# Two-layer trunk: top-k sparse attention, spatial gating, seven-product Strassen FFNs

A Trainium2 kernel in Tile, and a series of changes to it. Each change is traced through the code, then its result is given.

The kernel runs two layers over 1024 tokens held as two chunks of 512 columns; layer 0 is attention with a top-256 index selection, layer 1 a gated spatial mixer, and each ends in an FFN. Most matmul operands are split into a high and a low part, ACT and VectorE or GpSimd form the parts, and three matmuls accumulate them in PSUM. The FFN computes its gate and up projections by seven block products: `combo` forms the weight side, `moving` the activation side, and `early` and `late` combine the products into `g_d`, which `wd` then projects. Buffers come from tagged pools: 4 KiB `pg` pages, `wrp` for staged weights, `wsp` for split weights, `tmp` for 2 KiB tiles, and two PSUM pools of four banks. Tile orders every reader and writer of a tile and gives out slots per tag in the order of first writes.

## The inputs

The reference program's inputs, by name, type and shape:

~~~text
x: float32 [1, 1024, 1024]
c: float32 [1, 1024]
mod_w: float32 [2, 1024, 6144]
mod_b: float32 [2, 6144]
norm_mix_g: float32 [2, 1024]
norm_ffn_g: float32 [2, 1024]
a_w_in: float32 [1, 1024, 1864]
a_g_kv: float32 [1, 256]
a_g_kidx: float32 [1, 64]
a_b_kidx: float32 [1, 64]
a_w_uk: float32 [1, 8, 128, 256]
a_w_uv: float32 [1, 8, 256, 128]
a_w_o: float32 [1, 1024, 1024]
b_w_in: float32 [1, 1024, 4096]
b_ln_g: float32 [1, 2048]
b_ln_b: float32 [1, 2048]
b_w_s: float32 [1, 8, 128, 128]
b_b_s: float32 [1, 8, 128]
b_w_out: float32 [1, 2048, 1024]
ffn_w_gate: float32 [2, 1024, 2816]
ffn_w_up: float32 [2, 1024, 2816]
ffn_w_down: float32 [2, 2816, 1024]
final_g: float32 [1024]
~~~

## The kernel

This version passes the check below.

~~~python
from contextlib import ExitStack
import concourse.bass as bass
import concourse.tile as tile
from concourse import mybir
from concourse.masks import make_identity
from concourse._compat import with_exitstack
F32 = mybir.dt.float32
F32R = mybir.dt.float32r
BF16 = mybir.dt.bfloat16
I32 = mybir.dt.int32
I16 = mybir.dt.int16
AF = mybir.ActivationFunctionType
ALU = mybir.AluOpType
PSUM = bass.MemoryType.PSUM
DRAM = bass.MemoryType.DRAM
P = 128
D = 1024
T = 1024
KT = 8
CW = 512
NH = 8
NB = 8
TOPK = 256
FT = 22
GE = 16
EPS = 1e-6
NEG = -3.0e38
ATT_SCALE = 128 ** -0.5
IDX_SCALE = (8 ** -0.5) * (64 ** -0.5)
VSTEP = (1, 2)
SKEW = 2
G_MIX = (2, 8, 4)
G_FFN = (4, 3, 4)
G_OT = 6
G_ST = 2
V_MODB, V_NMIX, V_NFFN, V_FIN, V_GKV, V_LNG, V_LNB, V_N = 0, 96, 112, 128, 136, 138, 154, 170
@with_exitstack
def trunk(ctx, tc, xT, c, modT, vec, kgb, w_idx, w_a, wuk, wuv, wo, wg, wu, wd,
          bwu, bwv, bwo, bws, bbs, outT):
    nc = tc.nc
    PE, DVE, ACT, POOL, SP = nc.tensor, nc.vector, nc.scalar, nc.gpsimd, nc.sync
    cst = ctx.enter_context(tc.tile_pool(name="cst", bufs=1))
    pg = ctx.enter_context(tc.tile_pool(name="pg", bufs=37))
    sm = ctx.enter_context(tc.tile_pool(name="sm", bufs=4))
    psa = ctx.enter_context(tc.tile_pool(name="psa", bufs=4, space=PSUM))
    psb = ctx.enter_context(tc.tile_pool(name="psb", bufs=4, space=PSUM))
    drm = ctx.enter_context(tc.tile_pool(name="drm", bufs=1, space=DRAM))
    grp = ExitStack()
    def group(nwr, nws, nt, tag="t2"):
        nonlocal wrp, wsp, tmp, in_ffn
        grp.close()
        in_ffn = (nwr, nws, nt) == G_FFN
        wrp = grp.enter_context(tc.tile_pool(name="wrp", bufs=nwr))
        wsp = grp.enter_context(tc.tile_pool(name="wsp", bufs=nws))
        tmp = grp.enter_context(tc.tile_pool(name="tmp", bufs=nt))
    wrp = wsp = tmp = in_ffn = None
    group(2, 8, 4)
    def page(name, dt=F32):
        return pg.tile([P, 1024], dt, name=name, tag="pg")
    def t2(name, dt=F32):
        return tmp.tile([P, CW], dt, name=name, tag="t2")
    def pa(name):
        return psa.tile([P, CW], F32, name=name, tag="pa")
    def pb(name):
        return psb.tile([P, CW], F32, name=name, tag="pb")
    def hl(name):
        t = pg.tile([P, 2, CW], F32R, name=name, tag="pg")
        return t[:, 0, :], t[:, 1, :]
    def f(ap):
        return ap.bitcast(F32)
    def split_w(src, n, name, pool=None, eng=None, rpool=None):
        pl_, tag = pool or (wsp, "ws")
        rp, rtag = rpool or (wrp, "wr")
        r = rp.tile([P, 1024], F32, name=name + "r", tag=rtag)
        SP.dma_start(r[:, :n], src)
        h = pl_.tile([P, 1024], F32R, name=name + "h", tag=tag)
        l = pl_.tile([P, 1024], F32R, name=name + "l", tag=tag)
        ACT.copy(h[:, :n], r[:, :n])
        (eng or DVE).tensor_sub(l[:, :n], r[:, :n], f(h[:, :n]))
        return h, l
    def kslices(hl, n, w=P):
        h, l = hl
        return [(h[:, k * w:(k + 1) * w], l[:, k * w:(k + 1) * w]) for k in range(n)]
    def mm3(ps, st, mv, first, last):
        sh, sl = st
        mh, ml = mv
        PE.matmul(ps, sh, mh, start=first, stop=False)
        PE.matmul(ps, sh, ml, start=False, stop=False)
        PE.matmul(ps, sl, mh, start=False, stop=last)
    def acc_mm(ps, sts, mvs):
        n = len(sts)
        for i in range(n):
            mm3(ps, sts[i], mvs[i], i == 0, i == n - 1)
    def evac(ps, hi, lo):
        ACT.copy(hi, ps)
        DVE.tensor_sub(lo, ps, f(hi))
    SUM_ENG = {1: POOL, 2: POOL, 5: DVE, 6: POOL, 7: POOL}
    LO_ENG = {1: DVE, 2: DVE, 3: DVE, 4: POOL, 5: DVE, 6: DVE, 7: POOL}
    ident = cst.tile([P, P], F32, name="ident")
    make_identity(nc, ident)
    ones = cst.tile([P, P], F32, name="ones")
    DVE.memset(ones, 1.0)
    V = cst.tile([P, V_N], F32, name="V")
    SP.dma_start(V, vec)
    cb = page("cb")
    SP.dma_start(cb, c.to_broadcast([P, D]))
    cact = page("cact")
    ACT.activation(cact, cb, AF.Silu)
    modv = [cst.tile([P, 48], F32, name=f"modv{l}") for l in range(2)]
    asc = [[cst.tile([P, KT], F32, name=f"asc{l}{s}") for s in range(2)] for l in range(2)]
    def mod_dot(l, j, m=None):
        if m is None:
            m = wrp.tile([P, 1024], F32, name="md", tag="wr")
        SP.dma_start(m, modT[l, j])
        dot = sm.tile([P, 1], F32, name="dot")
        DVE.scalar_tensor_tensor(m, m, 1.0, cact, op0=ALU.mult, op1=ALU.mult, accum_out=dot)
        DVE.tensor_add(modv[l][:, j:j + 1], dot, V[:, V_MODB + 48 * l + j:V_MODB + 48 * l + j + 1])
    def mod_a(l, s, k):
        gcol = (V_NFFN if s else V_NMIX) + 8 * l + k
        j = 24 * s + 8 + k
        DVE.scalar_tensor_tensor(asc[l][s][:, k:k + 1], modv[l][:, j:j + 1], 1.0, V[:, gcol:gcol + 1],
                                 op0=ALU.add, op1=ALU.mult)
    def rsqrt_small(v, n):
        s = sm.tile([P, 8], F32, name="rs_s")
        ACT.activation(s[:, :n], v, AF.Sqrt)
        y0 = sm.tile([P, 8], F32, name="rs_y0")
        DVE.reciprocal(y0[:, :n], s[:, :n])
        t = sm.tile([P, 8], F32, name="rs_t")
        DVE.tensor_mul(t[:, :n], y0[:, :n], y0[:, :n])
        DVE.scalar_tensor_tensor(t[:, :n], t[:, :n], -0.5, v, op0=ALU.mult, op1=ALU.mult)
        y = sm.tile([P, 8], F32, name="rs_y")
        DVE.scalar_tensor_tensor(y[:, :n], t[:, :n], 1.5, y0[:, :n], op0=ALU.add, op1=ALU.mult)
        return y
    def rstd_bcast(xs, n_feat, acc=None, sqs=None):
        st = pb("st")
        if acc is None:
            acc = (tmp.tile([P, CW], F32, name="acc", tag="ot", bufs=G_OT) if in_ffn else
                   tmp.tile([P, CW], F32, name="acc", tag="acc", bufs=1))
        for k, x in enumerate(xs):
            if k == 0:
                ACT.activation(acc, x, AF.Square)
            else:
                sq = sqs[k] if sqs else t2("sq")
                ACT.activation(sq, x, AF.Square)
                DVE.tensor_add(acc, acc, sq)
        v = sm.tile([P, 8], F32, name="var")
        for b in range(4):
            PE.matmul(st[:, b:b + 1], acc[:, b * P:(b + 1) * P], ones[:, 0:1], start=True, stop=True)
        DVE.tensor_scalar(v[:, :4], st[:, :4], 1.0 / n_feat, EPS, op0=ALU.mult, op1=ALU.add)
        y = rsqrt_small(v[:, :4], 4)
        dg = t2("dg")
        DVE.tensor_mul(dg.rearrange("p (b t) -> p b t", b=4), ident[:, None, :].to_broadcast([P, 4, P]),
                       y[:, :4, None].to_broadcast([P, 4, P]))
        rb = pb("rb")
        PE.matmul(rb, ones, dg, start=True, stop=True)
        return rb
    def norm_k(x, rb, a, sh, k):
        xr = t2("xr")
        DVE.tensor_mul(xr, x, rb)
        h = t2("hf")
        ACT.activation(h, xr, AF.Identity, scale=a[:, k:k + 1], bias=sh[:, k:k + 1])
        hi, lo = hl("h")
        ACT.copy(hi, h)
        (POOL if k % 2 else DVE).tensor_sub(lo, h, f(hi))
        return hi, lo
    def norm_chunk(xp, ch, a, sh):
        cs = slice(ch * CW, ch * CW + CW)
        rb = rstd_bcast([x[:, cs] for x in xp], D)
        return [norm_k(xp[k][:, cs], rb, a, sh, k) for k in range(KT)]
    x0 = [page("x0") for _ in range(KT)]
    for ch in range(2):
        for k in range(KT):
            SP.dma_start(x0[k][:, ch * CW:(ch + 1) * CW], xT[k, :, ch * CW:(ch + 1) * CW])
    rbs = page("rbs")
    acc0 = page("acc0")
    sq0 = [page("sq0") for _ in range(KT)]
    for ch in range(2):
        cs = slice(ch * CW, ch * CW + CW)
        ACT.copy(rbs[:, cs], rstd_bcast([x[:, cs] for x in x0], D, acc0[:, cs], [t[:, cs] for t in sq0]))
    def mod_first(k):
        mod_dot(0, 8 + k, page("md"))
        mod_dot(0, k, page("md"))
        mod_a(0, 0, k)
    mod_first(0)
    wis = kslices(split_w(w_idx, 8 * 72, "wi", pool=(pg, "pg"), rpool=(pg, "pg")), KT, 72)
    wqi = [kslices(split_w(w_a[10 + i], 1024, "wqi", eng=POOL, rpool=(pg, "pg")), KT) for i in range(4)]
    h0 = [[], []]
    kwp = [psa.tile([P, CW], F32, name="kw_ps", tag="pa") for _ in range(2)]
    qip = {(0, 0): pa("qi_ps"), (1, 0): pa("qi_ps")}
    for i in range(4):
        qip[i, 1] = pb("qi_ps")
    Q0 = 256
    def q_in(hlk, ch):
        return [t[:, Q0:] for t in hlk] if ch == 0 else hlk
    for k in range(KT):
        for ch in range(2):
            cs = slice(ch * CW, ch * CW + CW)
            h0[ch].append(norm_k(x0[k][:, cs], rbs[:, cs], asc[0][0], modv[0][:, 0:8], k))
        if k + 1 < KT:
            mod_first(k + 1)
        for ch in range(2):
            mm3(kwp[ch][:72], wis[k], h0[ch][k], k == 0, k == KT - 1)
        for (i, ch), p in qip.items():
            n = CW if ch else CW - Q0
            mm3(p[:, :n], wqi[i][k], q_in(h0[ch][k], ch), k == 0, k == KT - 1)
    kw = page("kw")
    for ch in range(2):
        DVE.tensor_copy(kw[:72, ch * CW:(ch + 1) * CW], kwp[ch][:72])
    qiA = [page("qiA", F32R) for _ in range(2)]
    qiB = [page("qiB", F32R) for _ in range(4)]
    def q_slot(h, ch):
        if ch == 0:
            return qiA[h // 4][:, (h % 4) * 256:(h % 4 + 1) * 256]
        return qiB[h // 2][:, (h % 2) * CW:(h % 2 + 1) * CW]
    def q_out(i, ch, p):
        n = CW if ch else CW - Q0
        q0, q1 = q_slot(2 * i, ch), q_slot(2 * i + 1, ch)
        ACT.copy(q0[0:64], p[0:64, :n])
        DVE.tensor_sub(q0[64:128], p[0:64, :n], f(q0[0:64]))
        ACT.copy(q1[64:128], p[64:128, :n])
        DVE.tensor_sub(q1[0:64], p[64:128, :n], f(q1[64:128]))
    for (i, ch), p in qip.items():
        q_out(i, ch, p)
    for i in range(2, 4):
        p = pa("qi_ps")
        acc_mm(p[:, :CW - Q0], wqi[i], [q_in(a, 0) for a in h0[0]])
        q_out(i, 0, p)
    wc = [kslices(split_w(w_a[8 + i], 1024, "wc", eng=POOL), KT) for i in range(2)]
    knat = page("knat")
    kn = knat[:, :NB * 72].rearrange("p (b d) -> p b d", b=NB)
    for ch in range(2):
        p = pb("kn_ps")
        for b in range(4):
            PE.transpose(p[:, b * 72:(b + 1) * 72], kw[:72, (ch * 4 + b) * P:(ch * 4 + b + 1) * P], ident[:72, :72])
        DVE.tensor_copy(knat[:, ch * 288:(ch + 1) * 288], p[:, :288])
    gb = cst.tile([P, 2, 64], F32, name="gb")
    SP.dma_start(gb, kgb.to_broadcast([P, 128]).rearrange("p (a d) -> p a d", a=2))
    mv = cst.tile([P, NB, 2], F32, name="mv")
    for b in range(NB):
        st6 = sm.tile([P, 6], F32, name="st6")
        DVE.bn_stats(st6, kn[:, b, 0:64])
        DVE.bn_aggr(mv[:, b, :], st6)
    kv_ = sm.tile([P, NB], F32, name="kvar")
    DVE.tensor_scalar(kv_, mv[:, :, 1], EPS, None, op0=ALU.add)
    kr = rsqrt_small(kv_, NB)
    kdup = page("kdup")
    kd = kdup.rearrange("p (b u d) -> p b u d", b=NB, u=2)
    for b in range(NB):
        DVE.tensor_scalar(kd[:, b, 0, :], kn[:, b, 0:64], mv[:, b, 0:1], kr[:, b:b + 1],
                          op0=ALU.subtract, op1=ALU.mult)
    DVE.tensor_mul(kd[:, :, 0, :], kd[:, :, 0, :], gb[:, 0:1, :].to_broadcast([P, NB, 64]))
    DVE.tensor_add(kd[:, :, 1, :], kd[:, :, 0, :], gb[:, 1:2, :].to_broadcast([P, NB, 64]))
    DVE.tensor_copy(kd[:, :, 0, :], kd[:, :, 1, :])
    aw = cst.tile([P, NB, 8], F32, name="aw")
    sg = cst.tile([P, NB, 8], F32, name="sg")
    DVE.tensor_scalar(sg, kn[:, :, 64:72], 0.0, 2.0, op0=ALU.is_ge, op1=ALU.mult)
    DVE.tensor_scalar(sg, sg, -1.0, None, op0=ALU.add)
    DVE.scalar_tensor_tensor(aw, kn[:, :, 64:72], IDX_SCALE, sg, op0=ALU.mult, op1=ALU.mult)
    kiH, kiL = page("kiH", F32R), page("kiL", F32R)
    for ch in range(2):
        p = pb("kT_ps")
        for b in range(4):
            PE.transpose(p[:, b * P:(b + 1) * P], kdup[:, (ch * 4 + b) * P:(ch * 4 + b + 1) * P], ident)
        evac(p, kiH[:, ch * CW:(ch + 1) * CW], kiL[:, ch * CW:(ch + 1) * CW])
    ckv = [(page("ch", F32R), page("cl", F32R)) for _ in range(2)]
    def ckv_chunk(ch):
        cs = slice(ch * CW, ch * CW + CW)
        craw = page("cr").rearrange("p (a t) -> p a t", a=2)
        for i in range(2):
            p = pb("c_ps")
            acc_mm(p, wc[i], h0[ch])
            ACT.copy(craw[:, i, :], p)
        rb = rstd_bcast([craw[:, i, :] for i in range(2)], 256)
        for i in range(2):
            cr = craw[:, i, :]
            DVE.scalar_tensor_tensor(cr, cr, V[:, V_GKV + i:V_GKV + i + 1], rb, op0=ALU.mult, op1=ALU.mult)
            ACT.copy(ckv[i][0][:, cs], cr)
            POOL.tensor_sub(ckv[i][1][:, cs], cr, f(ckv[i][0][:, cs]))
    ckv_chunk(0)
    blocks = list(range(2, NB))
    ng = len(blocks)
    groups = ((0, 1), (2, 3), (4, 5))
    sc, bias = {}, {}
    p24 = page("sc")
    sc[2], sc[4] = p24[:, :384], p24[:, 384:1024]
    for qb in (3, 5):
        sc[qb] = page("sc")[:, :(qb + 1) * P]
    for qb in (6, 7):
        sc[qb] = wsp.tile([P, 1024], F32, name="scw", tag="ws")[:, :(qb + 1) * P]
    for qbs in ((3, 2, 1, 0), (5, 4), (7, 6)):
        t = pg.tile([P, 2048], BF16, name="bias", tag="pg")
        o = 0
        for qb in qbs:
            bias[qb] = t[:, o:o + (qb + 1) * P]
            o += (qb + 1) * P
    for qb in range(2):
        n = (qb + 1) * P
        POOL.memset(bias[qb], 0.0)
        dgn = bias[qb][:, qb * P:n]
        POOL.affine_select(out=dgn, in_=dgn, compare_op=ALU.is_ge, fill=NEG, base=0,
                           pattern=[[-1, P]], channel_multiplier=1)
    def idx_scores(qb):
        n = (qb + 1) * P
        s_ = sc[qb]
        for s0 in range(0, n, CW):
            w = min(CW, n - s0)
            for h in range(8):
                p = pa("lg_ps")
                c0 = (qb - 4) * P if qb >= 4 else (qb - 2) * P
                q = q_slot(h, qb // 4)[:, c0:c0 + P]
                PE.matmul(p[:, :w], q, kiH[:, s0:s0 + w], start=True, stop=False)
                PE.matmul(p[:, :w], q, kiL[:, s0:s0 + w], start=False, stop=True)
                r = p
                ACT.activation(r[:, :w], p[:, :w], AF.Relu, scale=aw[:, qb, h:h + 1])
                if h == 0:
                    DVE.tensor_scalar(s_[:, s0:s0 + w], r[:, :w], sg[:, qb, 0:1], None, op0=ALU.mult)
                else:
                    DVE.scalar_tensor_tensor(s_[:, s0:s0 + w], r[:, :w], sg[:, qb, h:h + 1], s_[:, s0:s0 + w],
                                             op0=ALU.mult, op1=ALU.add)
        dgn = s_[:, qb * P:n]
        POOL.affine_select(out=dgn, in_=dgn, compare_op=ALU.is_ge, fill=NEG, base=0,
                           pattern=[[-1, P]], channel_multiplier=1)
    er = pg.tile([P, 2, 1024], BF16, name="er", tag="pg")
    cnt = cst.tile([P, ng], F32, name="cnt")
    sgn = cst.tile([P, ng], F32, name="sgn")
    nth = cst.tile([P, ng], F32, name="nth")
    cand = cst.tile([P, ng], I32, name="cand")
    rej = cst.tile([P, ng], I32, name="rej")
    need = cst.tile([P, ng], F32, name="need")
    lim = cst.tile([P, ng], F32, name="lim")
    for i, qb in enumerate(blocks):
        POOL.memset(lim[:, i:i + 1], float(2 * TOPK - (qb + 1) * P))
    def count_ge(i, th):
        DVE.tensor_scalar(bias[blocks[i]], sc[blocks[i]], th, None, op0=ALU.is_ge, op1=ALU.add,
                          accum_out=cnt[:, i:i + 1])
    def topk_high(g):
        gs = slice(g[0], g[-1] + 1)
        for i in g:
            count_ge(i, 0.0)
        DVE.tensor_scalar(cand[:, gs], cnt[:, gs], float(TOPK), -1.0, op0=ALU.is_lt, op1=ALU.mult)
        DVE.tensor_scalar(cand[:, gs], cand[:, gs], 1 << 30, None, op0=ALU.bitwise_xor)
        for bit in range(30, 15, -1):
            DVE.tensor_scalar(nth[:, gs], f(cand[:, gs]), -0.999999, -2.0 ** -125, op0=ALU.mult, op1=ALU.add)
            for i in g:
                hw = sc[blocks[i]].bitcast(BF16).rearrange("p (n u) -> p n u", u=2)[:, :, 1]
                ACT.activation(bias[blocks[i]], hw, AF.Sign, bias=nth[:, i:i + 1], scale=1.0,
                               accum_out=sgn[:, i:i + 1])
            DVE.tensor_tensor(rej[:, gs], sgn[:, gs], lim[:, gs], op=ALU.is_lt)
            DVE.tensor_scalar(rej[:, gs], rej[:, gs], float(1 << bit), None, op0=ALU.mult)
            DVE.scalar_tensor_tensor(cand[:, gs], rej[:, gs], 1 << (bit - 1), cand[:, gs],
                                     op0=ALU.bitwise_xor, op1=ALU.bitwise_xor)
    def topk_low(g):
        gs = slice(g[0], g[-1] + 1)
        for bit in range(15, -1, -1):
            for i in g:
                count_ge(i, f(cand[:, i:i + 1]))
            DVE.tensor_scalar(rej[:, gs], cnt[:, gs], float(TOPK), float(1 << bit), op0=ALU.is_lt, op1=ALU.mult)
            DVE.scalar_tensor_tensor(cand[:, gs], rej[:, gs], (1 << bit) >> 1, cand[:, gs],
                                     op0=ALU.bitwise_xor, op1=ALU.bitwise_xor)
        for i in g:
            qb = blocks[i]
            n = (qb + 1) * P
            th = f(cand[:, i:i + 1])
            e, rk = er[:, 0, :n], er[:, 1, :n].bitcast(I16)
            DVE.tensor_scalar(bias[qb], sc[qb], th, None, op0=ALU.is_gt, op1=ALU.add, accum_out=cnt[:, i:i + 1])
            DVE.tensor_scalar(need[:, i:i + 1], cnt[:, i:i + 1], -1.0, float(TOPK), op0=ALU.mult, op1=ALU.add)
            DVE.tensor_scalar(e, sc[qb], th, None, op0=ALU.is_equal)
            DVE.tensor_tensor_scan(rk, e, e, 0.0, op0=ALU.add, op1=ALU.bypass)
            DVE.scalar_tensor_tensor(e, rk, need[:, i:i + 1], e, op0=ALU.is_le, op1=ALU.mult)
            DVE.scalar_tensor_tensor(bias[qb], bias[qb], -1.0, e, op0=ALU.add, op1=ALU.add)
            ACT.activation(bias[qb], bias[qb], AF.Copy, scale=-NEG)
    q_d = drm.tile([NH, P, T], F32, name="q_d")
    o_d = drm.tile([NH, P, CW], F32, name="o_d")
    WQ = {}
    def q_load(h):
        if h < NH:
            WQ[h] = kslices(split_w(w_a[h], 1024, "wq", eng=POOL), KT)
    def q_proj(h):
        w = WQ[h]
        q = wsp.tile([P, 1024], F32, name="qT", tag="ws")
        for ch in range(2):
            p = pb("q_ps")
            acc_mm(p, w, h0[ch])
            ACT.copy(q[:, ch * CW:(ch + 1) * CW], p)
        SP.dma_start(q_d[h], q)
        q_load(h + 1)
    mod_q = [(0, j) for j in range(16, 48)] + [(1, j) for j in range(48)]
    def filler(n=3, pages=False):
        for _ in range(n):
            if mod_q:
                mod_dot(*mod_q.pop(0), page("md") if pages else None)
    q_load(0)
    for i in groups[0]:
        idx_scores(blocks[i])
    for i in groups[2]:
        idx_scores(blocks[i])
    ckv_chunk(1)
    for h in range(0, 1):
        q_proj(h)
    for i in groups[1]:
        idx_scores(blocks[i])
    for h in range(1, 8):
        q_proj(h)
    topk_high(groups[0])
    topk_high(groups[2])
    topk_low(groups[0])
    topk_high(groups[1])
    topk_low(groups[2])
    topk_low(groups[1])
    def split_pg(src, n, name):
        r = wrp.tile([P, 1024], F32, name=name + "r", tag="wr")
        SP.dma_start(r[:, :n], src)
        h, l = hl(name)
        ACT.copy(h[:, :n], r[:, :n])
        POOL.tensor_sub(l[:, :n], r[:, :n], f(h[:, :n]))
        return h, l
    K = [[None] * NH for _ in range(2)]
    VV = [[None] * 4 for _ in range(2)]
    def prep(h, ch):
        cs = slice(ch * CW, ch * CW + CW)
        hp = h // 2
        wk = kslices(split_pg(wuk[h], 256, "wk"), 2)
        K[ch][h] = kh, kl = hl("k")
        p = pa("k_ps")
        acc_mm(p, wk, [(a[:, cs], b[:, cs]) for a, b in ckv])
        evac(p, kh, kl)
        if h % 2 == 0:
            wv = kslices(split_pg(wuv[hp], 512, "wv"), 2, 256)
            VV[ch][hp] = vh, vl = page("vh", F32R), page("vl", F32R)
            for b2 in range(2):
                p = pa("v_ps")
                for s in range(2):
                    b = 4 * ch + 2 * b2 + s
                    acc_mm(p[:, s * 256:(s + 1) * 256],
                           [(hh[:, b * P:(b + 1) * P], ll[:, b * P:(b + 1) * P]) for hh, ll in ckv], wv)
                evac(p, vh[:, b2 * CW:(b2 + 1) * CW], vl[:, b2 * CW:(b2 + 1) * CW])
        q = t2("q")
        SP.dma_start(q, q_d[h, :, cs])
        qh, ql = hl("q")
        ACT.copy(qh, q)
        POOL.tensor_sub(ql, q, f(qh))
        return qh, ql
    def scores(h, ch, q, Sp):
        qh, ql = q
        for qs in range(4):
            qb = 4 * ch + qs
            n = (qb + 1) * P
            if n > CW or qs in (0, 3):
                S = wsp.tile([P, 1024], F32, name="S", tag="ws")
                off = 0
            else:
                off = qs * (qs + 1) // 2 * P
            S_ = S[:, off:off + n]
            Sp.append(S_)
            nm = sm.tile([P, 4], F32, name="nm")
            for ci, s0 in enumerate(range(0, n, CW)):
                w_ = min(CW, n - s0)
                kh, kl = K[ci][h]
                p = pa("s_ps")
                mm3(p[:, :w_], (qh[:, qs * P:(qs + 1) * P], ql[:, qs * P:(qs + 1) * P]),
                    (kh[:, :w_], kl[:, :w_]), True, True)
                DVE.tensor_tensor_reduce(S_[:, s0:s0 + w_], p[:, :w_], bias[qb][:, s0:s0 + w_], 1.0,
                                         (nm[:, 0:1] if ci else NEG), ALU.add, ALU.max,
                                         accum_out=nm[:, ci:ci + 1])
                lastc = ci
            DVE.tensor_scalar(nm[:, 2:3], nm[:, lastc:lastc + 1], -ATT_SCALE, None, op0=ALU.mult)
            den = sm.tile([P, 2], F32, name="den")
            ACT.activation(S_, S_, AF.Exp, bias=nm[:, 2:3], scale=ATT_SCALE, accum_out=den[:, 0:1])
            DVE.reciprocal(den[:, 1:2], den[:, 0:1])
            ACT.activation(S_, S_, AF.Copy, scale=den[:, 1:2])
            yield
    oB = []
    def values(h, ch, Sp):
        nsb = 4 * (ch + 1)
        po = pa("o_ps")
        for sb in range(nsb):
            q0 = max(0, sb - 4 * ch)
            p = pb("pt_ps")
            for qs in range(q0, 4):
                PE.transpose(p[:, qs * P:(qs + 1) * P], Sp[qs][:, sb * P:(sb + 1) * P], ident)
            c0 = q0 * P
            ph, pl = hl("pT")
            ACT.copy(ph[:, c0:], p[:, c0:])
            DVE.tensor_sub(pl[:, c0:], p[:, c0:], f(ph[:, c0:]))
            vo = (sb % 4) * 256 + (h % 2) * P
            vh, vl = VV[sb // 4][h // 2]
            mm3(po[:, c0:], (vh[:, vo:vo + P], vl[:, vo:vo + P]),
                (ph[:, c0:], pl[:, c0:]), sb == 0, sb == nsb - 1)
            yield
        if ch:
            oh, ol = hl("o")
            evac(po, oh, ol)
            oB.append((oh, ol))
        else:
            o = t2("o")
            ACT.copy(o, po)
            SP.dma_start(o_d[h], o)
    units = [(h, ch) for ch in range(2) for h in range(NH)]
    qs_ = {0: prep(*units[0])}
    Sps = {}
    def steps(g, n):
        for _ in range(n):
            next(g, None)
    for u in range(len(units) + 1):
        if u + 1 < len(units):
            qs_[u + 1] = prep(*units[u + 1])
        sg_ = vg_ = None
        if u < len(units):
            Sps[u] = []
            sg_ = scores(*units[u], qs_.pop(u), Sps[u])
        if u:
            vg_ = values(*units[u - 1], Sps.pop(u - 1))
        for _ in range(5):
            if vg_ is not None:
                steps(vg_, VSTEP[units[u - 1][1]])
            if sg_ is not None:
                steps(sg_, 1)
        if vg_ is not None:
            steps(vg_, 10)
        if u < len(units) and units[u][1]:
            filler(3)
    for k in range(KT):
        mod_a(0, 1, k)
    x1 = [page("x1") for _ in range(KT)]
    def residual(ps, xk, ch, gate, src=None):
        cs = slice(ch * CW, ch * CW + CW)
        DVE.scalar_tensor_tensor(xk[:, cs], ps, gate, (xk[:, cs] if src is None else src), op0=ALU.mult, op1=ALU.add)
    g_d = drm.tile([FT, P, T], F32, name="g_d")
    def ot(name):
        return tmp.tile([P, CW], F32, name=name, tag="ot", bufs=G_OT)
    def mv_new():
        return {"raw": [], **{j: [] for j in range(1, 8)}}
    def part(raw, op, other, k, eng):
        hi, lo = hl("mv")
        if op is None:
            s = raw
        else:
            s = tmp.tile([P, CW], F32, name="ms", tag="st", bufs=G_ST)
            eng.tensor_tensor(s, raw, other, op=op)
        ACT.copy(hi, s)
        (POOL if k % 2 else DVE).tensor_sub(lo, s, f(hi))
        return hi, lo
    def norm_raw(x, rb, a, sh, k, h):
        xr = t2("xr")
        DVE.tensor_mul(xr, x, rb)
        ACT.activation(h, xr, AF.Identity, scale=a[:, k:k + 1], bias=sh[:, k:k + 1])
    def moving(xp, ch, a, sh, B):
        cs = slice(ch * CW, ch * CW + CW)
        rb = rstd_bcast([x[:, cs] for x in xp], D)
        for k in range(4):
            if ch == 0:
                r = page("hA")
                r = r[:, :CW], r[:, CW:]
                B["raw"].append(r)
            else:
                r = t2("hb"), t2("hd")
            for i in range(2):
                norm_raw(xp[k + 4 * i][:, cs], rb, a, sh, k + 4 * i, r[i])
            if ch == 0:
                B[2].append(part(r[0], None, None, k, None))
                B[4].append(part(r[1], ALU.subtract, r[0], k, POOL))
            else:
                a_, c_ = B["raw"][k]
                b_, d_ = r
                B[3].append(part(b_, ALU.subtract, d_, k, DVE))
                B[5].append(part(d_, None, None, k + 1, None))
                B[1].append(part(a_, ALU.add, d_, k, DVE))
                B[6].append(part(a_, ALU.add, b_, k + 1, POOL))
                B[7].append(part(c_, ALU.add, d_, k, DVE))
    x_d = [drm.tile([KT, P, T], F32, name="x_d") for _ in range(2)]
    def x_save(x, ch):
        cs = slice(ch * CW, ch * CW + CW)
        for k in range(KT):
            SP.dma_start(x_d[0][k, :, cs], x[k][:, cs])
    def ffn(l, x, B, pieces, filler):
        H = CW
        nst = [0]
        def load(i):
            r = []
            for src in (wg, wu):
                t = wrp.tile([P, 1024], F32, name="wgu", tag="wr")
                SP.dma_start(t, src[l, i])
                r += [t[:, :H], t[:, H:]]
            return r
        def combo(r, j, i):
            a11, a12, a21, a22 = r
            o = {3: (a11, None, None), 4: (a22, None, None), 5: (a11, a12, ALU.add), 2: (a21, a22, ALU.add),
                 1: (a11, a22, ALU.add), 6: (a21, a11, ALU.subtract), 7: (a12, a22, ALU.subtract)}[j]
            nst[0] += 1
            if nst[0] % 3:
                t = pg.tile([P, 2, H], F32R, name="wst", tag="pg")
            else:
                t = wsp.tile([P, 2, H], F32R, name="wst", tag="ws")
            if o[1] is None:
                s = o[0]
            else:
                s = tmp.tile([P, H], F32, name="wsum", tag="st", bufs=G_ST)
                SUM_ENG[j].tensor_tensor(s, o[0], o[1], op=o[2])
            ACT.copy(t[:, 0], s)
            LO_ENG[j].tensor_sub(t[:, 1], s, f(t[:, 0]))
            return [(t[:, 0, k * P:(k + 1) * P], t[:, 1, k * P:(k + 1) * P]) for k in range(4)]
        def prod(ps, r, j, i):
            w = combo(r, j, i)
            for k in range(4):
                sh, sl = w[k]
                mh, ml = B[j][k]
                PE.matmul(ps, sh, mh, start=k == 0, stop=False)
                PE.matmul(ps, sh, ml, start=False, stop=False)
                PE.matmul(ps, sl, mh, start=False, stop=k == 3)
        def early(i, r):
            p4, p2 = pa("p4"), pa("p2")
            prod(p4, r, 4, i)
            v = ot("v")
            ACT.copy(v, p4)
            prod(p2, r, 2, i)
            uA = ot("uA")
            DVE.tensor_add(uA, v, p2)
            return uA, v, p2
        def late(i, r, e):
            p3 = pb("p3")
            prod(p3, r, 3, i)
            u = ot("u")
            ACT.copy(u, p3)
            p5 = pb("p5")
            prod(p5, r, 5, i)
            gB = ot("gB")
            DVE.tensor_add(gB, u, p5)
            ACT.activation(gB, gB, AF.Silu)
            if e is None:
                e = early(i, r)
            uA, v, n2 = e
            DVE.tensor_sub(u, u, n2)
            DVE.tensor_sub(v, v, p5)
            p1 = pb("p1")
            prod(p1, r, 1, i)
            DVE.tensor_add(u, u, p1)
            DVE.tensor_add(v, v, p1)
            p6 = pa("p6")
            prod(p6, r, 6, i)
            DVE.tensor_add(u, u, p6)
            DVE.tensor_mul(u, u, gB)
            SP.dma_start(g_d[i, :, CW:], u)
            p7 = pb("p7")
            prod(p7, r, 7, i)
            DVE.tensor_add(v, v, p7)
            ACT.activation(v, v, AF.Silu)
            DVE.tensor_mul(v, v, uA)
            SP.dma_start(g_d[i, :, :CW], v)
        es = [early(i, load(i)) for i in range(SKEW)]
        yield None
        for i in range(FT):
            late(i, load(i), es[i] if i < SKEW else None)
            filler()
        starts = [sum(pieces[:i]) for i in range(len(pieces))]
        def get(pi, i, ch):
            r = t2("ga")
            SP.dma_start(r, g_d[starts[pi] + i, :, ch * CW:(ch + 1) * CW])
            hi, lo = hl("act")
            ACT.copy(hi, r)
            (POOL if i % 2 else DVE).tensor_sub(lo, r, f(hi))
            return hi, lo
        act = {}
        todo = [(pi, i, ch) for pi, nf in enumerate(pieces) for ch in range(2) for i in range(nf)]
        def fetch(n):
            for _ in range(n):
                if todo:
                    k = todo.pop(0)
                    act[k] = get(*k)
        fetch(2 * pieces[0])
        x[:] = [page("x1") for _ in range(KT)]
        for k in range(KT):
            SP.dma_start(x[k], x_d[0][k])
        for pi, nf in enumerate(pieces):
            f0 = starts[pi]
            last = pi == len(pieces) - 1
            for chs in ([[0], [1]] if last else [[0, 1]]):
                for m in range(KT):
                    w = kslices(split_w(wd[l, m, :, f0 * P:(f0 + nf) * P], nf * P, "wd"), nf)
                    for ch in chs:
                        p = pa("d_ps")
                        acc_mm(p, w, [act[pi, i, ch] for i in range(nf)])
                        residual(p, x[m], ch, modv[l][:, 40 + m:41 + m])
                    if not last:
                        fetch(2)
                if last:
                    yield chs[0]
    PIECES = [6, 6, 5, 5]
    M0 = mv_new()
    for ch in range(2):
        if ch == 0:
            os_ = []
            for h in range(NH):
                o = t2("o")
                SP.dma_start(o, o_d[h])
                oh, ol = hl("o")
                ACT.copy(oh, o)
                POOL.tensor_sub(ol, o, f(oh))
                os_.append((oh, ol))
        else:
            os_ = oB
        for m in range(KT):
            w = kslices(split_w(wo[m], 1024, "wo", eng=POOL), KT)
            xs = t2("xs")
            SP.dma_start(xs, xT[m, :, ch * CW:(ch + 1) * CW])
            p = pa("y_ps")
            acc_mm(p, w, os_)
            residual(p, x1[m], ch, modv[0][:, 16 + m:17 + m], xs)
        if ch == 0:
            group(*G_FFN)
        else:
            F0 = ffn(0, x1, M0, PIECES, filler)
            next(F0)
        moving(x1, ch, asc[0][1], modv[0][:, 24:32], M0)
        x_save(x1, ch)
    h2 = [None, None]
    for ch in F0:
        if ch == 0:
            while mod_q:
                mod_dot(*mod_q.pop(0))
            for s in range(2):
                for k in range(KT):
                    mod_a(1, s, k)
        h2[ch] = norm_chunk(x1, ch, asc[1][0], modv[1][:, 0:8])
    group(*G_MIX)
    z_d = drm.tile([NB, P, 2 * D], F32, name="z_d")
    st = cst.tile([P, NB, 4, 6], F32, name="zst")
    for fc in range(4):
        wv = []
        for k2 in range(4):
            w = split_w(bwv[fc, k2], 1024, "wbv", pool=(pg, "pg") if fc % 2 else None)
            wv += kslices(w, 2, 512)
        for b in range(NB):
            p = pb("z_ps")
            o = (b % 4) * P
            acc_mm(p, [(hh[:, o:o + P], ll[:, o:o + P]) for hh, ll in h2[b // 4]], wv)
            z = t2("z")
            ACT.activation(z, p, AF.Gelu)
            DVE.bn_stats(st[:, b, fc, :], z)
            SP.dma_start(z_d[b, :, fc * CW:(fc + 1) * CW], z)
    zmv = cst.tile([P, NB, 2], F32, name="zmv")
    for b in range(NB):
        DVE.bn_aggr(zmv[:, b, :], st[:, b].rearrange("p a s -> p (a s)"))
    zv = sm.tile([P, NB], F32, name="zvar")
    DVE.tensor_scalar(zv, zmv[:, :, 1], EPS, None, op0=ALU.add)
    zr_ = rsqrt_small(zv, NB)
    zr = cst.tile([P, NB], F32, name="zr")
    DVE.tensor_copy(zr, zr_)
    M1 = mv_new()
    for g in range(8):
        ws3 = pg.tile([P, 8, P], F32, name="ws3", tag="pg")
        wc = sm.tile([P, 2, P], F32R, name="wc", bufs=2)
        SP.dma_start(ws3[:, 0, :], bws[:, g * P:(g + 1) * P])
        POOL.affine_select(out=ws3[:, 0, :], in_=ws3[:, 0, :], compare_op=ALU.is_ge, fill=0.0, base=0,
                           pattern=[[1, P]], channel_multiplier=-1)
        SP.dma_start(ws3[:, 2, :], bbs[:, g * P:(g + 1) * P].to_broadcast([P, P]))
        ACT.copy(wc[:, 0, :], ws3[:, 0, :])
        DVE.tensor_sub(wc[:, 1, :], ws3[:, 0, :], f(wc[:, 0, :]))
        p = pb("rw_ps")
        PE.matmul(p[:, :P], ones, ws3[:, 0, :], start=True, stop=True)
        ACT.copy(ws3[:, 1, :], p[:, :P])
        vn = []
        for i in range(2):
            zg = page("zg")
            vh_, vl_ = page("vnh", F32R), page("vnl", F32R)
            src = z_d[i * 4:(i + 1) * 4, :, g * 256:(g + 1) * 256].rearrange("b p e -> p b e")
            SP.dma_start(zg.rearrange("p (b e) -> p b e", b=4), src)
            for b in range(4):
                DVE.tensor_scalar(zg[:, b * 256:(b + 1) * 256], zg[:, b * 256:(b + 1) * 256],
                                  zmv[:, i * 4 + b, 0:1], zr[:, i * 4 + b:i * 4 + b + 1],
                                  op0=ALU.subtract, op1=ALU.mult)
            ACT.copy(vh_, zg)
            POOL.tensor_sub(vl_, zg, f(vh_))
            vn.append((vh_, vl_))
        ys = [[None, None], [None, None]]
        for e in range(2):
            j = 2 * g + e
            b2 = ws3[:, 3 + e, :]
            DVE.scalar_tensor_tensor(b2, ws3[:, 1, :], V[:, V_LNB + j:V_LNB + j + 1], ws3[:, 2, :],
                                     op0=ALU.mult, op1=ALU.add)
            wus = kslices(split_w(bwu[j], 1024, "wbu"), KT)
            for ch in range(2):
                pu = pa("bu_ps")
                acc_mm(pu, wus, h2[ch])
                u = t2("u")
                ACT.activation(u, pu, AF.Gelu)
                pm = pb("mx_ps")
                for b in range(4):
                    o = b * 256 + e * P
                    mm3(pm[:, b * P:(b + 1) * P], (vn[ch][0][:, o:o + P], vn[ch][1][:, o:o + P]),
                        (wc[:, 0, :], wc[:, 1, :]), True, True)
                y = t2("y")
                DVE.scalar_tensor_tensor(y.rearrange("p (b t) -> p b t", b=4), pm.rearrange("p (b t) -> p b t", b=4),
                                         V[:, V_LNG + j:V_LNG + j + 1], b2[:, None, :].to_broadcast([P, 4, P]),
                                         op0=ALU.mult, op1=ALU.add)
                DVE.tensor_mul(y, y, u)
                yh, yl = hl("y")
                ACT.copy(yh, y)
                DVE.tensor_sub(yl, y, f(yh))
                ys[ch][e] = (yh, yl)
        last = g == 7
        for chs in ([[0], [1]] if last else [[0, 1]]):
            for m4 in range(2):
                w = split_w(bwo[m4, g], 1024, "wbo")
                for mi in range(4):
                    m = m4 * 4 + mi
                    wm = [(w[0][:, (mi * 2 + k) * P:(mi * 2 + k + 1) * P],
                           w[1][:, (mi * 2 + k) * P:(mi * 2 + k + 1) * P]) for k in range(2)]
                    for ch in chs:
                        p = pa("bo_ps")
                        acc_mm(p, wm, ys[ch])
                        residual(p, x1[m], ch, modv[1][:, 16 + m:17 + m])
            if last:
                if chs[0] == 0:
                    group(*G_FFN)
                else:
                    F1 = ffn(1, x1, M1, PIECES, lambda: None)
                    next(F1)
                moving(x1, chs[0], asc[1][1], modv[1][:, 24:32], M1)
                x_save(x1, chs[0])
    for ch in F1:
        cs = slice(ch * CW, ch * CW + CW)
        rb = rstd_bcast([x[:, cs] for x in x1], D)
        for k in range(KT):
            o = t2("o")
            DVE.scalar_tensor_tensor(o, x1[k][:, cs], V[:, V_FIN + k:V_FIN + k + 1], rb, op0=ALU.mult, op1=ALU.mult)
            SP.dma_start(outT[k, :, cs], o)
    grp.close()
def _layout(i):
    import numpy as np
    def ca(a):
        return np.ascontiguousarray(a)
    def wt(w, width=128):
        k, m = w.shape
        return ca(w.reshape(k // 128, 128, m // width, width).transpose(2, 1, 0, 3)).reshape(m // width, 128, -1)
    def cols(v):
        return np.reshape(v, (-1, 128)).T
    i = {k: np.asarray(v) for k, v in i.items()}
    a = {}
    a["xT"] = ca(i["x"][0].T).reshape(8, 128, 1024)
    a["c"] = ca(i["c"].reshape(1, 1024))
    a["modT"] = ca(i["mod_w"].transpose(0, 2, 1)).reshape(2, 48, 128, 1024)
    a["vec"] = ca(np.concatenate([cols(i[n]) for n in (
        "mod_b", "norm_mix_g", "norm_ffn_g", "final_g", "a_g_kv", "b_ln_g", "b_ln_b")], axis=1))
    a["kgb"] = ca(np.concatenate([i["a_g_kidx"], i["a_b_kidx"]], axis=1))
    win = i["a_w_in"][0]
    a["w_idx"] = ca(win[:, 1792:1864].reshape(8, 128, 72).transpose(1, 0, 2)).reshape(128, 576)
    a["w_a"] = wt(win[:, :1792])
    uk = i["a_w_uk"][0]
    a["wuk"] = ca(uk.transpose(0, 2, 1).reshape(8, 2, 128, 128).transpose(0, 2, 1, 3)).reshape(8, 128, 256)
    uv = i["a_w_uv"][0]
    a["wuv"] = ca(uv.reshape(4, 2, 2, 128, 128).transpose(0, 3, 2, 1, 4)).reshape(4, 128, 512)
    a["wo"] = wt(i["a_w_o"][0])
    a["wg"] = np.stack([wt(i["ffn_w_gate"][l]) for l in range(2)])
    a["wu"] = np.stack([wt(i["ffn_w_up"][l]) for l in range(2)])
    a["wd"] = np.stack([wt(i["ffn_w_down"][l]) for l in range(2)])
    bi = i["b_w_in"][0]
    a["bwu"] = wt(bi[:, :2048])
    bv = bi[:, 2048:].reshape(4, 2, 128, 4, 512)
    a["bwv"] = ca(bv.transpose(3, 0, 2, 1, 4)).reshape(4, 4, 128, 1024)
    bo = i["b_w_out"][0].reshape(8, 2, 128, 2, 4, 128)
    a["bwo"] = ca(bo.transpose(3, 0, 2, 4, 1, 5)).reshape(2, 8, 128, 1024)
    a["bws"] = ca(i["b_w_s"][0].transpose(2, 0, 1)).reshape(128, 1024)
    a["bbs"] = ca(i["b_b_s"].reshape(1, 1024))
    return a
def kernel(**inputs):
    import numpy as np
    import concourse.bacc as bacc
    from concourse.bass_utils import run_bass_kernel_spmd
    arrays = _layout(inputs)
    nc = bacc.Bacc("TRN2", target_bir_lowering=False, num_devices=1)
    args = [nc.dram_tensor(n, a.shape, mybir.dt.from_np(a.dtype), kind="ExternalInput").ap()
            for n, a in arrays.items()]
    args.append(nc.dram_tensor("outT", (8, 128, 1024), F32, kind="ExternalOutput").ap())
    with tile.TileContext(nc) as tc:
        trunk(tc, *args)
    r = run_bass_kernel_spmd(nc, [arrays], core_ids=[0])
    o = np.asarray(r.results[0]["outT"])
    return np.ascontiguousarray(o.reshape(1024, 1024).T).reshape(1, 1024, 1024)
~~~

## The check

Each version is built for the chip and then run in the instruction-level simulator with its race detector on. The run must end, and the outputs must be finite and agree with the reference within bounds. A version can fail by a data race (a PSUM bank conflict among them), a semaphore race, a deadlock, NaN or inf, wrong values, a read of memory that it has not written, or a refusal by the build. The simulator fills memory that was never written with NaN and refuses most reads of bytes that still belong to an earlier tile. Tile gives a tile its slot at its first write; tiles of one tag take their slots in the order in which the code first writes them, while other ready work may be reordered; a deadlock over slots is found when the kernel is built.

## Change 1, to the kernel above

~~~diff
--- before.py
+++ after.py
@@ -615,7 +615,7 @@
             prod(p2, r, 2, i)
             uA = ot("uA")
             DVE.tensor_add(uA, v, p2)
-            return uA, v, p2
+            return p2, uA, v
         def late(i, r, e):
             p3 = pb("p3")
             prod(p3, r, 3, i)
~~~

The change makes `early` return its three results in the order `p2, uA, v` instead of `uA, v, p2`, and touches nothing else. Two things are to be checked: whether the unpacking `uA, v, n2 = e` in `late` binds each name to the buffer its later arithmetic expects, and whether each `DVE` instruction in `late` that uses those names has legal, correct operands.

Write P1 to P7 for the seven products. `early` copies P4 into the tile `v`, leaves P2 in the PSUM tile `p2`, and stores P2 + P4 in the tile `uA`. It now ends with `return p2, uA, v`, while `late` still unpacks `uA, v, n2 = e`. In `late`, therefore, `uA` names the PSUM tile with P2, `v` names P2 + P4, and `n2` names P4.

The operands are legal: `DVE.tensor_sub(v, v, p5)` and `DVE.tensor_mul(v, v, uA)` each take one PSUM tensor, which is the limit the Trainium skill's PSUM page gives for VectorE. The values are not the ones needed. Chunk 1's up projection is P1 - P2 + P3 + P6, but `DVE.tensor_sub(u, u, n2)` removes P4 in place of P2.

Chunk 0's gate is P1 + P4 - P5 + P7, but `v` starts with P2 already in it. After `AF.Silu` it is multiplied by P2 alone, where the up projection P2 + P4 belongs. Both halves of `g_d` are wrong for every `i`, and `wd` carries them into `x`.

Verdict: it gives wrong values.

Result: the version gave wrong values.

~~~text
output 0 (1, 1024, 1024): relative error 1.261e+00 (under 2e-2 is asked for); farthest at (0, 984, 411): -30.701602935791016 for 65.60688018798828
~~~

## Change 2, to the kernel above

~~~diff
--- before.py
+++ after.py
@@ -30,7 +30,7 @@
 VSTEP = (1, 2)
 SKEW = 2
 G_MIX = (2, 8, 4)
-G_FFN = (4, 3, 4)
+G_FFN = (2, 4, 4)
 G_OT = 6
 G_ST = 2
 V_MODB, V_NMIX, V_NFFN, V_FIN, V_GKV, V_LNG, V_LNB, V_N = 0, 96, 112, 128, 136, 138, 154, 170
@@ -47,9 +47,8 @@
     drm = ctx.enter_context(tc.tile_pool(name="drm", bufs=1, space=DRAM))
     grp = ExitStack()
     def group(nwr, nws, nt, tag="t2"):
-        nonlocal wrp, wsp, tmp, in_ffn
+        nonlocal wrp, wsp, tmp
         grp.close()
-        in_ffn = (nwr, nws, nt) == G_FFN
         wrp = grp.enter_context(tc.tile_pool(name="wrp", bufs=nwr))
         wsp = grp.enter_context(tc.tile_pool(name="wsp", bufs=nws))
         tmp = grp.enter_context(tc.tile_pool(name="tmp", bufs=nt))
~~~

The change sets `G_FFN` to two `wrp` and four `wsp` buffers, and stops `group` from declaring or assigning `in_ffn`. Two things are to be checked: whether two `wr` slots let each `load(i)` pair, the `md` tiles and the `wd` staging tiles follow one another without a deadlock, and whether `rstd_bcast` reads a defined `in_ffn` and gets an `acc` tile that fits in `tmp`.

Each `load(i)` first-writes two `wr` tiles. In `es = [early(i, load(i)) for i in range(SKEW)]` the first pair has no reader past the combos of its own `early`, which come ahead of the second pair's DMAs. `late` reads its pair up to product 7; `filler()` follows, with one `md` live at a time. `split_w` stages one `wr` tile and needs two of the four `ws` slots. Walking the code in order, no first write meets two live `wr` tiles already, so code order itself is a schedule that two slots satisfy; `ws` gains a slot and `t2`, `ot`, `st` and `pg` keep theirs, so no circle can form.

`wrp = wsp = tmp = in_ffn = None` still binds `in_ffn` in `trunk`. `rstd_bcast` reads None there and takes the one-slot tag `acc`, whose last readers, four matmuls into `st`, precede the next call. In the FFN group `tmp` holds 4 `t2`, 6 `ot`, 2 `st` and 1 `acc` tiles of 2 KiB, 26 KiB. With `wrp` at 8 and `wsp` at 16 that is 50 KiB, where the group took 52. Adding 148 KiB of `pg` gives 198 KiB.

Verdict: it passes the check.

Result: the version passed the check.

## Change 3, on top of change 2

~~~diff
--- before.py
+++ after.py
@@ -29,8 +29,8 @@
 IDX_SCALE = (8 ** -0.5) * (64 ** -0.5)
 VSTEP = (1, 2)
 SKEW = 2
-G_MIX = (2, 8, 4)
-G_FFN = (2, 4, 4)
+G_MIX = (2, 7, 4)
+G_FFN = (2, 3, 4)
 G_OT = 6
 G_ST = 2
 V_MODB, V_NMIX, V_NFFN, V_FIN, V_GKV, V_LNG, V_LNB, V_N = 0, 96, 112, 128, 136, 138, 154, 170
@@ -40,7 +40,7 @@
     nc = tc.nc
     PE, DVE, ACT, POOL, SP = nc.tensor, nc.vector, nc.scalar, nc.gpsimd, nc.sync
     cst = ctx.enter_context(tc.tile_pool(name="cst", bufs=1))
-    pg = ctx.enter_context(tc.tile_pool(name="pg", bufs=37))
+    pg = ctx.enter_context(tc.tile_pool(name="pg", bufs=38))
     sm = ctx.enter_context(tc.tile_pool(name="sm", bufs=4))
     psa = ctx.enter_context(tc.tile_pool(name="psa", bufs=4, space=PSUM))
     psb = ctx.enter_context(tc.tile_pool(name="psb", bufs=4, space=PSUM))
@@ -52,8 +52,8 @@
         wrp = grp.enter_context(tc.tile_pool(name="wrp", bufs=nwr))
         wsp = grp.enter_context(tc.tile_pool(name="wsp", bufs=nws))
         tmp = grp.enter_context(tc.tile_pool(name="tmp", bufs=nt))
-    wrp = wsp = tmp = in_ffn = None
-    group(2, 8, 4)
+    wrp = wsp = tmp = None
+    group(2, 7, 4)
     def page(name, dt=F32):
         return pg.tile([P, 1024], dt, name=name, tag="pg")
     def t2(name, dt=F32):
@@ -133,8 +133,7 @@
     def rstd_bcast(xs, n_feat, acc=None, sqs=None):
         st = pb("st")
         if acc is None:
-            acc = (tmp.tile([P, CW], F32, name="acc", tag="ot", bufs=G_OT) if in_ffn else
-                   tmp.tile([P, CW], F32, name="acc", tag="acc", bufs=1))
+            acc = tmp.tile([P, CW], F32, name="acc", tag="acc", bufs=1)
         for k, x in enumerate(xs):
             if k == 0:
                 ACT.activation(acc, x, AF.Square)
@@ -566,14 +565,8 @@
                 B[1].append(part(a_, ALU.add, d_, k, DVE))
                 B[6].append(part(a_, ALU.add, b_, k + 1, POOL))
                 B[7].append(part(c_, ALU.add, d_, k, DVE))
-    x_d = [drm.tile([KT, P, T], F32, name="x_d") for _ in range(2)]
-    def x_save(x, ch):
-        cs = slice(ch * CW, ch * CW + CW)
-        for k in range(KT):
-            SP.dma_start(x_d[0][k, :, cs], x[k][:, cs])
     def ffn(l, x, B, pieces, filler):
         H = CW
-        nst = [0]
         def load(i):
             r = []
             for src in (wg, wu):
@@ -584,12 +577,8 @@
         def combo(r, j, i):
             a11, a12, a21, a22 = r
             o = {3: (a11, None, None), 4: (a22, None, None), 5: (a11, a12, ALU.add), 2: (a21, a22, ALU.add),
-                 1: (a11, a22, ALU.add), 6: (a21, a11, ALU.subtract), 7: (a12, a22, ALU.subtract)}[j]
-            nst[0] += 1
-            if nst[0] % 3:
-                t = pg.tile([P, 2, H], F32R, name="wst", tag="pg")
-            else:
-                t = wsp.tile([P, 2, H], F32R, name="wst", tag="ws")
+                 1: (a11, a22, ALU.add), 6: (a11, a21, ALU.subtract), 7: (a12, a22, ALU.subtract)}[j]
+            t = wsp.tile([P, 2, H], F32R, name="wst", tag="ws")
             if o[1] is None:
                 s = o[0]
             else:
@@ -598,12 +587,12 @@
             ACT.copy(t[:, 0], s)
             LO_ENG[j].tensor_sub(t[:, 1], s, f(t[:, 0]))
             return [(t[:, 0, k * P:(k + 1) * P], t[:, 1, k * P:(k + 1) * P]) for k in range(4)]
-        def prod(ps, r, j, i):
+        def prod(ps, r, j, i, first=True):
             w = combo(r, j, i)
             for k in range(4):
                 sh, sl = w[k]
                 mh, ml = B[j][k]
-                PE.matmul(ps, sh, mh, start=k == 0, stop=False)
+                PE.matmul(ps, sh, mh, start=first and k == 0, stop=False)
                 PE.matmul(ps, sh, ml, start=False, stop=False)
                 PE.matmul(ps, sl, mh, start=False, stop=k == 3)
         def early(i, r):
@@ -614,7 +603,7 @@
             prod(p2, r, 2, i)
             uA = ot("uA")
             DVE.tensor_add(uA, v, p2)
-            return uA, v, p2
+            return p2, uA, v
         def late(i, r, e):
             p3 = pb("p3")
             prod(p3, r, 3, i)
@@ -627,28 +616,25 @@
             ACT.activation(gB, gB, AF.Silu)
             if e is None:
                 e = early(i, r)
-            uA, v, n2 = e
-            DVE.tensor_sub(u, u, n2)
+            p2, uA, v = e
             DVE.tensor_sub(v, v, p5)
             p1 = pb("p1")
             prod(p1, r, 1, i)
             DVE.tensor_add(u, u, p1)
-            DVE.tensor_add(v, v, p1)
-            p6 = pa("p6")
-            prod(p6, r, 6, i)
-            DVE.tensor_add(u, u, p6)
+            prod(p2, r, 6, i, False)
+            DVE.tensor_sub(u, u, p2)
             DVE.tensor_mul(u, u, gB)
             SP.dma_start(g_d[i, :, CW:], u)
-            p7 = pb("p7")
-            prod(p7, r, 7, i)
-            DVE.tensor_add(v, v, p7)
+            prod(p1, r, 7, i, False)
+            DVE.tensor_add(v, v, p1)
             ACT.activation(v, v, AF.Silu)
             DVE.tensor_mul(v, v, uA)
             SP.dma_start(g_d[i, :, :CW], v)
-        es = [early(i, load(i)) for i in range(SKEW)]
+        rs = [load(i) for i in range(SKEW)]
+        es = [early(i, rs[i]) for i in range(SKEW)]
         yield None
         for i in range(FT):
-            late(i, load(i), es[i] if i < SKEW else None)
+            late(i, rs[i] if i < SKEW else load(i), es[i] if i < SKEW else None)
             filler()
         starts = [sum(pieces[:i]) for i in range(len(pieces))]
         def get(pi, i, ch):
@@ -666,9 +652,6 @@
                     k = todo.pop(0)
                     act[k] = get(*k)
         fetch(2 * pieces[0])
-        x[:] = [page("x1") for _ in range(KT)]
-        for k in range(KT):
-            SP.dma_start(x[k], x_d[0][k])
         for pi, nf in enumerate(pieces):
             f0 = starts[pi]
             last = pi == len(pieces) - 1
@@ -710,7 +693,6 @@
             F0 = ffn(0, x1, M0, PIECES, filler)
             next(F0)
         moving(x1, ch, asc[0][1], modv[0][:, 24:32], M0)
-        x_save(x1, ch)
     h2 = [None, None]
     for ch in F0:
         if ch == 0:
@@ -815,7 +797,6 @@
                     F1 = ffn(1, x1, M1, PIECES, lambda: None)
                     next(F1)
                 moving(x1, chs[0], asc[1][1], modv[1][:, 24:32], M1)
-                x_save(x1, chs[0])
     for ch in F1:
         cs = slice(ch * CW, ch * CW + CW)
         rb = rstd_bcast([x[:, cs] for x in x1], D)
~~~

The change resizes the pools, keeps `x1` resident, puts every `wst` in `wsp`, reuses the first loads through `rs`, and accumulates products 6 and 7 onto `p2` and `p1`. Two things are to be checked: whether the tiles held by `rs` can all get `wrp` slots given the first-write order of `wst`, and whether `p2` and `p1` carry the right terms and signs at each read.

`rs = [load(i) for i in range(SKEW)]` first-writes four `wr` tiles in a row, and `wrp` has two slots. The pair of `rs[0]` takes both. Its last readers are the combos of `late` at `i = 0`, down to product 7, which reads `a12` and `a22`. The first `wgu` of `rs[1]` must wait for them.

That `late` opens with product 3, whose `wst` is a `ws` tile. `early` on `rs[1]` writes its two `wst` tiles earlier in the code, and first writes of one tag keep code order. The first of these is `ACT.copy(t[:, 0], s)` with `s` the `a22` of `rs[1]`, which the waiting `load(1)` should fill. The circle is closed. The same `early` also owes a `wsum` in tag `st`, so the `ms` tiles of `moving` for chunk 1 queue behind it, and `hb`, `hd` and `xr` fill the four `t2` slots.

The arithmetic at the second place is right: `u` subtracts P2 - P6 from `p2`, reads P1 from `p1`, and `v` later reads P1 + P7. The build stops on the slots.

Verdict: it deadlocks.

Result: the version deadlocked.

~~~text
DeadlockException: Deadlock detected!
Tile wgu_5833 (needed by I-5834, InstDMACopy from kernel.py::574) is waiting for a slot of tag 'wr' of pool 'wrp' (bufs=2); all of that tag's slots are held by wgu_5829, wgu_5831.
Tile hd_5988 (needed by I-5994, InstActivation from kernel.py::544) is waiting for a slot of tag 't2' of pool 'tmp' (bufs=4); all of that tag's slots are held by hb_5956, hb_5987, hd_5957, xr_5992.
If the tiles on a line above must be live at the same time, raise bufs= for their tag or give some of them another tag.
  line 854, in kernel: with tile.TileContext(nc) as tc:
~~~

## Change 4, to the kernel above

~~~diff
--- before.py
+++ after.py
@@ -585,7 +585,7 @@
         def combo(r, j, i):
             a11, a12, a21, a22 = r
             o = {3: (a11, None, None), 4: (a22, None, None), 5: (a11, a12, ALU.add), 2: (a21, a22, ALU.add),
-                 1: (a11, a22, ALU.add), 6: (a21, a11, ALU.subtract), 7: (a12, a22, ALU.subtract)}[j]
+                 1: (a11, a22, ALU.add), 6: (a11, a21, ALU.subtract), 7: (a12, a22, ALU.subtract)}[j]
             nst[0] += 1
             if nst[0] % 3:
                 t = pg.tile([P, 2, H], F32R, name="wst", tag="pg")
~~~

The change swaps the operands of the subtraction that `combo` performs for product 6, from `a21` minus `a11` to `a11` minus `a21`. Two things are to be checked: whether the sign with which `late` adds `p6` into `u` agrees with the weight combination that `combo` forms, and whether the moving operand `B[6]` built in `moving` has the sign that this combination requires.

Let a, c be the upper and lower halves of chunk 0's activations and b, d those of chunk 1. `late` builds `u` from P3 = a11(b - d), subtracts P2 = (a21 + a22)a, adds P1 = (a11 + a22)(a + d), and then runs `DVE.tensor_add(u, u, p6)`. The first three give a22·d + a11·a + a11·b - a21·a. Chunk 1's up projection is a21·b + a22·d, so the term still owed is (a21 - a11)(a + b). `combo` now forms `6: (a11, a21, ALU.subtract)`, the negative of that weight, and the add keeps its sign.

In `moving` the other factor is `B[6].append(part(a_, ALU.add, b_, k + 1, POOL))`, which is a + b with a plus sign. It matches the owed term and brings no second minus to cancel the swapped weight.

`u` is therefore short by 2(a21 - a11)(a + b) for each of the 22 values of `i`. It is multiplied by `gB` and stored in `g_d[i, :, CW:]`, so chunk 1 of both FFNs receives wrong values.

Verdict: it gives wrong values.

Result: the version gave wrong values.

~~~text
output 0 (1, 1024, 1024): relative error 9.929e-01 (under 2e-2 is asked for); farthest at (0, 996, 350): 19.619516372680664 for -71.39762115478516
~~~
